# A change to a kernel

A Trainium2 kernel in raw Bass. Each change is traced through the code before it is run; then its result is given, and at the end why.

## The inputs

From the reference program:

~~~python
D_MODEL = 1024
BATCH = 1
SEQ = 256
DEPTH = 2
CHUNK = 64
Q_BLOCK = 128
N_MIXERS = 2
EPS = 1e-6
A_HEADS = 8
A_LAT = 128
IDX_HEADS = 8
IDX_DIM = 64
TOPK_MAX = 256
A_Q_COLS = A_HEADS * A_LAT
A_IN_COLS = A_Q_COLS + A_LAT + IDX_HEADS * IDX_DIM + IDX_DIM + IDX_HEADS
B_HEADS = D_MODEL // 256
B_DK = D_MODEL // B_HEADS
B_DV = 2 * B_DK
B_IN_COLS = 2 * D_MODEL + 2 * (B_HEADS * B_DV)
ROPE_BASE = 10000.0
D_FF = 2816
CONV_W = 3
N_A = (DEPTH + N_MIXERS - 1) // N_MIXERS
N_B = DEPTH // N_MIXERS
DEPTH_2 = 1
D_INNER = 2 * D_MODEL
SSD_HEAD_DIM = 64
SSD_HEADS = D_INNER // SSD_HEAD_DIM
SSD_GROUPS = 4
SSD_HEADS_PER_GROUP = SSD_HEADS // SSD_GROUPS
SSD_STATE = 128
CONV_WIDTH = 4
CHUNK_2 = 128
XBC_WIDTH = D_INNER + 2 * SSD_GROUPS * SSD_STATE
DT_MIN = 0.001
DT_MAX = 0.1
POOL_WINDOWS = (2, 4, 8, 16)
POOL_GROUPS = len(POOL_WINDOWS)
POOL_WIDTH = D_MODEL
POOL_GROUP_WIDTH = POOL_WIDTH // POOL_GROUPS
N_BRANCHES = 2
D_FF_2 = 4 * D_MODEL
N_MOD = 6
NORM_EPS = 1e-5
def setup_inputs(seed=0):
    out = dict(first_inputs(seed))
    for name, value in second_inputs(seed + 1).items():
        if name != "x":
            out[name + "_2"] = value
    return out
def setup_inputs(seed=0):
    import zlib
    import numpy as np
    out = dict(_drawn_inputs(seed))
    spreads = {}
    factors = {'a_q_g': 8.0,
     'a_k_g': 7.49,
     'b_out_g': 5.631,
     'f_conv_b': 4.674,
     'b_ada_2': 3.62,
     'norm_mix_w_2': 2.911,
     'conv_b_2': 36.677,
     'd_skip_2': 156.948,
     'ssd_norm_w_2': 5.224,
     'norm_mlp_w_2': 3.694}
    for name, (base, spread) in spreads.items():
        noise = np.random.default_rng([zlib.crc32(name.encode()), seed]).standard_normal(out[name].shape)
        drawn = base * np.exp(spread * noise) if base else spread * noise
        out[name] = __import__('jax').numpy.asarray(drawn.astype(out[name].dtype))
    for name, factor in factors.items():
        out[name] = (out[name] * factor).astype(out[name].dtype)
    return out
~~~

## The kernel

This version passes the check below. Parts that the changes do not touch are left out, as marked.

~~~python
from contextlib import ExitStack
import numpy as np
import concourse.bass as bass
from concourse import mybir
F32 = mybir.dt.float32
F32R = mybir.dt.float32r
BF16 = mybir.dt.bfloat16
ALU = mybir.AluOpType
ACT = mybir.ActivationFunctionType
AX = mybir.AxisListType
P = 128
SEQ, DM = 256, 1024
NT = DM // P
NB = SEQ // P
FF_PAIRS = 2816 // P
# ... lines 16 to 18 left out
GROUPS, GROUP_HEADS, SSD_HEADS, SSD_P = 4, 8, 32, 64
EPS_A, EPS_B = 1e-6, 1e-5
MASKED, TAKEN = -3.0e38, -3.3e38
SEEN = 384
# ... lines 23 to 31 left out
S_DT = S_FFN1 + 3 * FF_PAIRS
S_GRP = S_DT + 1
# ... lines 34 to 46 left out
COL, PARAMS = {}, 0
# ... lines 48 to 50 left out
_widths = [("ident", P), ("ones", P), ("halves", 2), ("dup", P), ("cos", SEQ), ("sin", SEQ), ("decay", HEADS_B * SEEN),
           ("admit", SEEN), ("tri", SEEN), ("ramp", 4 * 16)]
CC, CONSTS = {}, 0
for _name, _w in _widths:
    CC[_name] = CONSTS
    CONSTS += _w
def val(base, it=None, step=0):
# ... lines 58 to 60 left out
        self.eng, self.sem, self.n, self.it, self.per = eng, sem, 0, None, 0
# ... lines 62 to 66 left out
        self.it, self.per, self.start = it, per, self.n
    def leave(self, turns):
        assert self.n - self.start == self.per, (self.n - self.start, self.per)
        self.n, self.it, self.per = self.start + self.per * turns, None, 0
def build(nc, x, stream, ada, c_rows, params, consts, out):
    ctx = ExitStack()
    with ctx:
# ... lines 74 to 80 left out
        a_hi, a_lo = sb("a_hi", [P, NT, SEQ], F32R), sb("a_lo", [P, NT, SEQ], F32R)
# ... lines 82 to 91 left out
        par, con = sb("par", [P, PARAMS]), sb("con", [P, CONSTS])
# ... lines 93 to 100 left out
        arena = sb("arena", [P, ARENA])
        ps = ctx.enter_context(nc.psum_tensor("ps", [P, 8, 512], F32))
        top = [0]
        def area(*shape):
            n = int(np.prod(shape))
            piece = arena[:, top[0]:top[0] + n]
            top[0] += n
            assert top[0] <= ARENA, top[0]
            names = " ".join(f"d{i}" for i in range(len(shape)))
            if len(shape) == 1:
                return piece
            return piece.rearrange(f"p ({names}) -> p {names}", **{f"d{i}": s for i, s in enumerate(shape)})
        def const(name, n, rows=P, at=0):
            return con[0:rows, CC[name] + at:CC[name] + at + n]
        def pcol(name, at=0, rows=P, n=1):
            return par[0:rows, COL[name] + at:COL[name] + at + n]
        ident, ones = const("ident", P), const("ones", P)
# ... lines 118 to 123 left out
        a_hi_ready, a_ready = sem("a_hi_ready"), sem("a_ready")
# ... lines 125 to 140 left out
        def split_hi(act, s, it=None, ds=0):
# ... lines 142 to 145 left out
        def split_lo(dve, s, it=None, ds=0):
# ... lines 147 to 149 left out
        def slab_ready(pe, s, it=None, ds=0):
# ... lines 151 to 155 left out
        def slab_gemm(pe, s, o, hi, lo, it=None, ds=0, first=True, last=True, each=None):
            slab_ready(pe, s, it, ds)
            for k in range(NT):
                if each:
                    each(k)
                t = slice(k * P, (k + 1) * P)
                mm = mm3(pe, o, w_hi[:, s % RING, t], w_lo[:, s % RING, t], hi[:, k], lo[:, k],
                         first and k == 0, last and k == NT - 1)
            mm.then_inc(w_used, 1)
        def two_slabs(pe, s, outs, hi, lo, each):
            slab_ready(pe, s + 1)
            for k in range(NT):
                each(k)
                t = slice(k * P, (k + 1) * P)
                for i, o in enumerate(outs):
                    n = (s + i) % RING
                    mm = mm3(pe, o, w_hi[:, n, t], w_lo[:, n, t], hi[:, k], lo[:, k], k == 0, k == NT - 1)
                    if k == NT - 1:
                        mm.then_inc(w_used, 1)
        def both_slab(pe, s, bank, both, it=None, ds=0, first=True, last=True):
# ... lines 176 to 181 left out
        def down_slab(pe, s, hi, lo, first, last, it=None, ds=0):
# ... lines 183 to 226 left out
        def ready(s, base):
            def wait_on(pe):
                def each(k):
                    pe.wait_ge(s, base + k + 1)
                return each
            return wait_on
# ... lines 233 to 250 left out
        def row_root(act, r, sums, at, bank, n, eps, it=None):
            act.wait_ge(sums, at)
            act.activation(row_y, ps[:, bank, 0:SEQ], ACT.Abs_reciprocal_sqrt, bias=eps_cols[eps], scale=1.0 / n).then_inc(root_ready, 1)
        def row_inv(dve, step, r, bank, n, eps, o, done, it=None):
# ... lines 255 to 268 left out
        def vec_inv(dve, step, v, eps):
# ... lines 270 to 272 left out
            step(dve.tensor_scalar(diag[:, 0], ident, inv_tok[:, 0:1], None, ALU.mult))
            dve.tensor_scalar(diag[:, 1], ident, inv_tok[:, 1:2], None, ALU.mult).then_inc(diag_ready, 1)
        def act_prep_pair(act, v, j, g):
            for m in (2 * j, 2 * j + 1):
                if g:
                    act.wait_ge(res_ready, NT * v + m + 1)
                    act.activation(a_hi[:, m], res[:, m], ACT.Copy, scale=pcol(g, m)).then_inc(a_hi_ready, 1)
            act.wait_ge(res_ready, NT * v + 2 * j + 2)
            act.activation(sq[:, 2 * j:2 * j + 2], res[:, 2 * j:2 * j + 2], ACT.Square).then_inc(sq_ready, 2)
        def act_prep(act, v, m, g):
            act.wait_ge(res_ready, NT * v + m + 1)
            act.activation(a_hi[:, m], res[:, m], ACT.Copy, scale=pcol(g, m)).then_inc(a_hi_ready, 1)
# ... lines 285 to 288 left out
        def vec_prep(dve, v, m, g):
            dve.wait_ge(a_hi_ready, NT * v + m + 1)
            dve.scalar_tensor_tensor(out=a_lo[:, m], in0=res[:, m], scalar=pcol(g, m), in1=a_hi[:, m].bitcast(F32),
                                     op0=ALU.mult, op1=ALU.subtract).then_inc(a_ready, 1)
        def hi_ahead(act, s, it=None, ds=0):
            if s < SLABS:
                split_hi(act, s, it, ds)
        def lo_ahead(dve, s, it=None, ds=0):
            if s < SLABS:
                split_lo(dve, s, it, ds)
        def out_pe(pe, s0, two, hi, lo, taken, base, each=(None, None)):
            for m in range(NT):
# ... lines 301 to 303 left out
                if two:
                    slab_gemm(pe, s0 + 2 * m, o, hi, lo, last=False, each=None if m else each[0])
                    slab_gemm(pe, s0 + 2 * m + 1, o, hi[:, NT:2 * NT], lo[:, NT:2 * NT], first=False, each=None if m else each[1])
                else:
                    slab_gemm(pe, s0 + m, o, hi, lo, each=None if m else each[0])
# ... lines 309 to 343 left out
        def dot(dve, i, o, it=None, loads=0):
# ... lines 345 to 386 left out
        def attention_pe(pe):
# ... lines 388 to 393 left out
            for m in range(NT):
                if m in (0, 4):
                    pe.wait_ge(x_in if m == 0 else x_in_2, 16)
                for b in range(NB):
                    mm = pe.transpose(x_part(m)[:, b * P:(b + 1) * P], x_tok[:, b, m * P:(m + 1) * P], ident)
# ... lines 399 to 401 left out
            def operand(k):
                pe.wait_ge(a_ready, k + 1)
            def in_slab(n, each=None):
                slab_gemm(pe, n, ps[:, in_bank(n), 0:SEQ], a_hi, a_lo, each=each)
            def key_sums(n):
# ... lines 407 to 409 left out
                for b in range(NB):
# ... lines 411 to 413 left out
                    elif n == 1:
                        pe.matmul(ps[:, 6, 2 + b:3 + b], key_squares[0:IDX_DIM, 1, t], ones[0:IDX_DIM, 0:1], start=True, stop=True)
                        mm = pe.matmul(ps[:, 6, 32 + 8 * b:40 + 8 * b], kw_f[64:72, t], con[64:72, CC["ident"] + 64:CC["ident"] + 72],
# ... lines 417 to 457 left out
            for b in range(NB):
                mm = pe.transpose(ps[:, 2, b * P:(b + 1) * P], c_f[:, b * P:(b + 1) * P], ident)
# ... lines 460 to 487 left out
            def turn(h):
# ... lines 489 to 491 left out
                for c in range(3):
                    mm = pe.transpose(ps[:, 6, c * P:(c + 1) * P], prob[:, h % 2, c * P:(c + 1) * P], ident)
# ... lines 494 to 525 left out
        def attention_act(act):
# ... lines 527 to 531 left out
            def high(m):
                act.wait_ge(turned, m // 2 + 1)
                act.activation(a_hi[:, m], x_part(m), ACT.Copy, scale=pcol("mix_g0", m)).then_inc(a_hi_ready, 1)
# ... lines 535 to 550 left out
            def relu(n):
# ... lines 552 to 554 left out
                act.activation(rel[:, n % 2], ps[:, 4 + n % 2, :], ACT.Relu).then_inc(rel_ready, 1)
# ... lines 556 to 581 left out
            for b in range(NB):
                ins = act.activation(c_tok[:, b], ps[:, 2, b * P:(b + 1) * P], ACT.Copy, scale=inv_tok[:, b:b + 1])
# ... lines 584 to 605 left out
            def exps(h):
# ... lines 607 to 609 left out
                for b in range(NB):
                    act.activation(prob[:, h % 2, q_part[b]], logit[:, h % 2, q_part[b]], ACT.Exp, bias=low[:, h % 2, b:b + 1],
                                   scale=q_scale[:, b, h:h + 1], accum_out=mass[:, h % 2, b:b + 1]).then_inc(exp_ready, 1)
# ... lines 613 to 620 left out
            act.activation(table_probe[:, 2:3], ident[:, 0:1], ACT.Exp).then_inc(act_step, 1)
# ... lines 622 to 642 left out
        def attention_vec(dve, step):
# ... lines 644 to 646 left out
            def lower(m):
                dve.wait_ge(a_hi_ready, m // 2 * 2 + 2)
                dve.scalar_tensor_tensor(out=a_lo[:, m], in0=x_part(m), scalar=pcol("mix_g0", m), in1=a_hi[:, m].bitcast(F32),
                                         op0=ALU.mult, op1=ALU.subtract).then_inc(a_ready, 1)
# ... lines 651 to 673 left out
            for o, scale in ((inv_lat, 1.0 / LAT), (inv_idx, 1.0 / IDX_DIM), (inv_w, float((HEADS_A * IDX_DIM) ** -0.5))):
                ins = dve.scalar_tensor_tensor(out=o, in0=inv_tok[:, :], scalar=scale, in1=inv_tok[:, :], op0=ALU.mult, op1=ALU.mult)
# ... lines 676 to 683 left out
            for i in range(4):
                ins = dve.tensor_scalar(diag[:, i], ident, rs_root[:, i:i + 1], inv_tok[:, i % 2:i % 2 + 1], ALU.mult, ALU.mult)
# ... lines 686 to 802 left out
        def ffn_pe(pe, L, s0, v):
            def up_half(p, half, it=None, each=None):
                if p >= 2:
                    pe.wait_ge(f["up_out"], val(2 * FF_PAIRS * L + 2 * (p - 2) + half + 1, it, 2 * UNROLL))
                slab_gemm(pe, pair_at(s0, p) + half, ps[:, 6 - 2 * (p % 2) + half, 0:SEQ], a_hi, a_lo, it, 3 * UNROLL, each=each)
# ... lines 808 to 813 left out
            if L:
                up_half(0, 0, each=ready(a_ready, NT * v)(pe))
# ... lines 816 to 818 left out
            else:
                two_slabs(pe, s0, [ps[:, 6 + half, 0:SEQ] for half in range(2)], a_hi, a_lo, ready(a_ready, NT * v)(pe))
# ... lines 821 to 835 left out
        def ffn_act(act, L, s0, v, next_gain):
# ... lines 837 to 839 left out
            def tap(p, half, it=None):
# ... lines 841 to 843 left out
                act.activation(conv[:, p % 2, half], up[:, p % 2, half], ACT.Identity, bias=prm(p, 6 + half, it),
                               scale=prm(p, 3 * half + 2, it)).then_inc(f["tap"], 1)
# ... lines 846 to 853 left out
            def pair(p, it=None):
# ... lines 855 to 859 left out
                if p == 0:
                    norm_root(act, v, EPS_A)
                    act.activation(table_probe[:, 5 + L:6 + L], ident[:, 0:1], ACT.Silu).then_inc(act_step, 1)
# ... lines 863 to 1003 left out
        def retention_pe(pe):
            def v_slab(s, i, it):
                slab_ready(pe, s, it, HEAD)
                for kk in range(2):
                    k = 2 * i + kk
                    w = slice(kk * 512, (kk + 1) * 512)
                    for b in range(NB):
                        t = slice(b * P, (b + 1) * P)
                        mm = mm3(pe, ps[:, 4 + b, :], a_hi[:, k, t], a_lo[:, k, t], w_hi[:, s % RING, w], w_lo[:, s % RING, w],
# ... lines 1013 to 1033 left out
            def head(h, it=None):
                for j in range(12):
# ... lines 1036 to 1042 left out
                    elif h == 0 and j == 0:
                        two_slabs(pe, own, [ps[:, i, 0:SEQ] for i in range(2)], a_hi, a_lo, ready(a_ready, 2 * NT)(pe))
                    elif h or j > 1:
                        slab_gemm(pe, own, ps[:, j % 4, 0:SEQ], a_hi, a_lo, it, HEAD)
# ... lines 1047 to 1059 left out
            def tile_of(n):
                def each(k):
                    pe.wait_ge(y_operand, n + k + 1)
                return each
            out_pe(pe, S_BOUT, True, b_hi, b_lo, res_ready, 3 * NT, (tile_of(0), tile_of(NT)))
        def retention_act(act):
            def head(h, it=None):
# ... lines 1067 to 1069 left out
                for j in range(12):
# ... lines 1071 to 1074 left out
                    if j == 7:
                        act.wait_ge(w_used, val(s + 1, it, HEAD))
                        for b in range(NB):
                            act.activation(v_tok[:, b], ps[:, 4 + b, :], ACT.Copy, scale=inv_tok[:, b:b + 1]).then_inc(v_ready, 1)
# ... lines 1079 to 1094 left out
        def retention_vec(dve, step):
# ... lines 1096 to 1104 left out
            def head(h, it=None):
# ... lines 1106 to 1112 left out
                for j in range(12):
# ... lines 1114 to 1126 left out
                    if j == 7:
                        dve.wait_ge(qk_ready, per_head(1, 1, h, it))
                        dve.tensor_tensor(decayed, ps[:, 7, 0:SEEN], const("decay", SEEN) if it is None else con[:, bass.ds(it * SEEN + CC["decay"] + SEEN * h, SEEN)],
# ... lines 1130 to 1169 left out
        mlp_shift = mod[:, MOD[5][1]:MOD[5][1] + NT].unsqueeze(2).broadcast_to((P, NT, 2))
        def mix_shift(m):
            return mod[:, m:m + 1]
        def mod_act(act):
            def gain(m):
                act.wait_ge(res_ready, NT * 4 + m + 1)
                act.activation(gained[:, m], res[:, m], ACT.Copy, scale=eff_scale[:, 0, m:m + 1]).then_inc(gained_ready, 1)
# ... lines 1177 to 1182 left out
            for m in range(NT):
                act.wait_ge(scaled_ready, m + 1)
                act.activation(a_hi[:, m], gained[:, m], ACT.Identity, bias=mix_shift(m)).then_inc(a_hi_ready, 1)
        def mod_vec(dve, step):
# ... lines 1187 to 1193 left out
            def scale(m):
                dve.wait_ge(gained_ready, m + 1)
                dve.tensor_tensor(gained[:, m], gained[:, m], inv[:, :], ALU.mult).then_inc(scaled_ready, 1)
            def low(m):
                dve.wait_ge(a_hi_ready, NT * 4 + m + 1)
                dve.scalar_tensor_tensor(out=a_lo[:, m], in0=gained[:, m], scalar=mix_shift(m), in1=a_hi[:, m].bitcast(F32),
                                         op0=ALU.add, op1=ALU.subtract).then_inc(a_ready, 1)
            scale(0)
            scale(1)
            for m in range(NT):
                if m + 2 < NT:
                    scale(m + 2)
                low(m)
        GRP = 12
        top[0] = 0
        u_f = area(NT, SEQ)
        cv = area(6, SEQ)
        z_s = area(4, SEQ)
        inv_s = area(SEQ)
        tail = top[0]
        x_tok2 = area(NB, 512)
        y_seen = area(4 * SEQ + 2 * SEEN)
        y_f = y_seen[:, 0:4 * SEQ].rearrange("p (a t) -> p a t", a=4)
        seen = [y_seen[:, c:c + SEEN] for c in (4 * SEQ, 4 * SEQ + SEEN, 0, SEEN)]
        cum_rows = nc.dram_tensor("cum_rows", (GROUPS, GROUP_HEADS * SEQ), F32, kind="Internal").ap()
        cum_all = c_hi.bitcast(F32)
        cb = area(SEEN)
        cum = area(SEQ)
        dt_tok, cum_tok = area(NB, SSD_HEADS), area(NB, SSD_HEADS)
# ... lines 1223 to 1229 stand in the diff
        gates = area(2 * NT, SEQ)
        top[0] = 0
        merged = area(2, SEQ)
        part, low_part = area(2, 2, SEQ), area(2, 2, SEQ)
        assert top[0] <= tail
        win = [cv[:, 0:2], cv[:, 2:4]]
        dt_x_ready, dt_e_ready, decay_a, dt_ready = sem("dt_x_ready"), sem("dt_e_ready"), sem("decay_a"), sem("dt_ready")
        tap_done, conv_done, act_done, z_done, u_done = (sem(n) for n in ("tap_done", "conv_done", "act_done", "z_done", "u_done"))
        cb_ready, cb_masked, own_ready, own_copied = sem("cb_ready"), sem("cb_masked"), sem("own_ready"), sem("own_copied")
        x_turned, x_tok_ready = sem("x_turned"), sem("x_tok_ready")
        rows_stored, rows_landed, first_gaps, gap_ready, exp_done, seen_ready, y_done = (
            sem(n) for n in ("rows_stored", "rows_landed", "first_gaps", "gap_ready", "exp_done", "seen_ready", "y_done"))
        yz_ready, ysq_ready, ysum_ready, inv_s_ready = (sem(n) for n in ("yz_ready", "ysq_ready", "ysum_ready", "inv_s_ready"))
        z_silu, yn_ready, yhi_ready, yssd_ready = sem("z_silu"), sem("yn_ready"), sem("yhi_ready"), sem("yssd_ready")
        gate_ready, pooled_ready, pooled_hi, pooled_operand = (sem(n) for n in ("gate_ready", "pooled_ready", "pooled_hi", "pooled_operand"))
        pw_ready, pw_hi, pw_operand = sem("pw_ready"), sem("pw_hi"), sem("pw_operand")
        parts_ready, merged_ready, merged_hi, merged_operand = (sem(n) for n in ("parts_ready", "merged_ready", "merged_hi", "merged_operand"))
        low_parts, parts_gated = sem("low_parts"), sem("parts_gated")
        POOL_AT = (1, 4, 6, 9)
        def gate_at(m):
            return S_GATE + m + (2 if m >= GATES_FIRST else 0)
        def in_group(n, per, g, it):
            return val(n + per * g, it, per)
# ... lines 1253 to 1259 stand in the diff
                elif 2 <= j < 4 and g:
                    pe.wait_ge(u_done, in_group(j - 1, 2, g - 1, it))
                elif 4 <= j < 10:
                    pe.wait_ge(conv_done, in_group(j - 3, 6, g, it))
                elif j >= 10:
                    pe.wait_ge(z_done, in_group(j - 9, 4, g, it))
                slab_gemm(pe, S_GRP + GRP * g + j, ps[:, j % 4, 0:SEQ], a_hi, a_lo, it, GRP)
            def tail_sums(g, it):
                pe.wait_ge(sq_added, in_group(ADDED_SSD + 2, 2, g, it))
                pe.matmul(ps[:, 5, 0:SEQ], ones, sq[:, 0], start=True, stop=True).then_inc(ysum_ready, 1)
            def group(g, it=None):
                def products():
                    if g:
                        pe.wait_ge(yz_ready, in_group(1, 1, g - 1, it))
                    else:
                        pe.wait_ge(dt_x_ready, 1)
                    pe.wait_ge(act_done, in_group(2, 6, g, it))
                    for b in range(NB):
                        mm = pe.matmul(ps[:, 4, b * SEQ:b * SEQ + SEQ - b * P], cv[:, 0, b * P:(b + 1) * P], cv[:, 1, b * P:SEQ],
                                       start=True, stop=True)
                    mm.then_inc(cb_ready, 1)
                def turn_steps():
                    pe.wait_ge(dt_x_ready, 1)
                    for b in range(NB):
                        mm = pe.matmul(ps[:, 5, SSD_HEADS * b:SSD_HEADS * (b + 1)], dt_x[0:SSD_HEADS, b * P:(b + 1) * P],
                                       con[0:SSD_HEADS, CC["ident"]:CC["ident"] + SSD_HEADS], start=True, stop=True)
                    mm.then_inc(own_ready, 1)
                def running():
                    pe.wait_ge(dt_x_ready, 3)
                    pe.matmul(ps[0:SSD_HEADS, 5, SEQ:2 * SEQ], dt_tok[:, 0], steps, start=True, stop=False)
                    pe.matmul(ps[0:SSD_HEADS, 5, SEQ + P:2 * SEQ], dt_tok[:, 1], steps[:, 0:P], start=False, stop=True).then_inc(own_ready, 1)
# ... lines 1291 to 1298 stand in the diff
                    if g:
                        pe.wait_ge(inv_s_ready, in_group(1, 1, g - 1, it))
                    else:
                        pe.wait_ge(own_copied, 1)
                    for b in range(NB):
                        for t in range(4):
                            mm = pe.transpose(ps[:, 5 + b, t * P:(t + 1) * P], cv[:, 2 + t, b * P:(b + 1) * P], ident)
                        mm.then_inc(x_turned, 1)
                def head_pair(q):
                    pe.wait_ge(seen_ready, in_group(2 * q + 2, 8, g, it))
                    if q == 0:
                        pe.wait_ge(x_tok_ready, in_group(2, 2, g, it))
                    if q == 2:
                        pe.wait_ge(cb_masked, in_group(1, 1, g, it))
                    pair = (2 * q, 2 * q + 1)
                    o = [ps[SSD_P * i:SSD_P * (i + 1), 7 if q < 2 else 4, (q % 2) * SEQ:(q % 2 + 1) * SEQ] for i in range(2)]
                    for i, j in enumerate(pair):
                        pe.matmul(o[i], x_tok2[:, 0, j * SSD_P:(j + 1) * SSD_P], seen[j % 4][:, 0:SEQ], start=True, stop=False)
                    for i, j in enumerate(pair):
# ... lines 1318 to 1324 stand in the diff
                        products()
                    if j == 0 and not g:
                        turn_steps()
                    if j == 3 and not g:
                        running()
                    if j == 4 and not g:
                        own()
                    if j == 6:
                        turn()
                    if j >= 8:
                        head_pair(j - 8)
            group(0)
            with pe.Fori(0, GROUPS - 1) as it:
                group(1, it)
            def pools():
                pe.wait_ge(pooled_operand, GROUPS)
                pe.wait_ge(yssd_ready, GROUPS)
                for a in range(2):
                    s = S_POOL + a
                    slab_ready(pe, s)
                    for n in range(4):
                        for k in range(2):
                            t = slice((2 * n + k) * P, (2 * n + k + 1) * P)
                            i = 4 * a + 2 * (n // 2) + k
                            mm = mm3(pe, ps[:, 4 + 2 * a + n // 2, (n % 2) * SEQ:(n % 2 + 1) * SEQ], w_hi[:, s % RING, t], w_lo[:, s % RING, t],
                                     c_hi[:, i], c_lo[:, i], k == 0, k == 1)
                    mm.then_inc(w_used, 1)
            for m in range(2 * NT):
# ... lines 1353 to 1360 left out
                slab_gemm(pe, gate_at(m), ps[:, m % 4, 0:SEQ], a_hi, a_lo)
# ... lines 1362 to 1366 left out
            def merge_tile(m, it=None):
# ... lines 1368 to 1373 left out
                else:
                    slab_gemm(pe, s, ps[:, bank, 0:SEQ], b_hi, b_lo, last=False)
                    slab_gemm(pe, s + 1, ps[:, bank, 0:SEQ], b_hi[:, NT:2 * NT], b_lo[:, NT:2 * NT], first=False)
                    slab_gemm(pe, s + 2, ps[:, bank + 1, 0:SEQ], c_hi, c_lo)
# ... lines 1378 to 1382 left out
            out_pe(pe, S_WOUT, False, a_hi, a_lo, res_ready, 5 * NT, (ready(merged_operand, 0)(pe),))
        def ssd_act(act):
            mod_act(act)
            act.activation(c_hi_wide[:, :, SEQ:SEQ + 2], mlp_shift, ACT.Copy).then_inc(shift_hi, 1)
            hi_ahead(act, S_DT + 4)
            act.activation(neg_a[0:SSD_HEADS, :], pcol("a_log", 0, SSD_HEADS), ACT.Exp).then_inc(decay_a, 1)
            def tail(j, g, it):
                if j == 1:
                    act.wait_ge(yz_ready, in_group(1, 1, g, it))
                    act.activation(sq[:, 0:4], z_s, ACT.Square).then_inc(ysq_ready, 1)
                if j == 3:
                    row_root(act, RS_SSD + g, ysum_ready, in_group(1, 1, g, it), 5, 512, EPS_B, it)
                if j == 6:
                    act.wait_ge(yn_ready, in_group(1, 1, g, it))
                    o = slice(4 * g, 4 * g + 4) if it is None else bass.ds(it * 4 + 4 * g, 4)
                    act.activation(b_hi[:, o], y_f, ACT.Copy).then_inc(yhi_ready, 1)
            def group(g, it=None):
                def prm(t, j):
                    c = COL["grp"] + 38 * g + 5 * t + j
                    return par[:, c:c + 1] if it is None else par[:, bass.ds(it * 38 + c, 1)]
                def used(j):
                    act.wait_ge(w_used, val(S_GRP + GRP * g + j + 1, it, GRP))
                def silu(j):
                    act.wait_ge(conv_done, in_group(j + 1, 6, g, it))
                    act.activation(cv[:, j], cv[:, j], ACT.Silu).then_inc(act_done, 1)
                def gaps(k):
                    for b in range(NB):
# ... lines 1410 to 1417 stand in the diff
                    else:
# ... lines 1419 to 1432 stand in the diff
                    act.wait_ge(z_done, in_group(4, 4, g, it))
                    act.activation(z_s, z_s, ACT.Silu).then_inc(z_silu, 1)
                for j in range(GRP):
                    if g and j != 6:
                        tail(j, g - 1, it)
# ... lines 1438 to 1446 stand in the diff
                        gate_silu()
                    used(j)
                    if j < 6:
                        act.activation(cv[:, j], ps[:, j % 4, 0:SEQ], ACT.Identity, bias=prm(j, 4), scale=prm(j, 3)).then_inc(tap_done, 1)
                        if j == 0 and not g:
                            act.wait_ge(dt_x_ready, 2)
                            act.activation(dt_e, dt_e, ACT.Exp, scale=-1.0).then_inc(dt_e_ready, 1)
                    elif j < 10:
                        act.activation(z_s[:, j - 6], ps[:, j % 4, 0:SEQ], ACT.Copy).then_inc(z_done, 1)
                    else:
                        o = u_f[:, 2 * g + j - 10] if it is None else u_f[:, bass.ds(it * 2 + 2 * g + j - 10, 1)].rearrange("p a t -> p (a t)")
                        act.activation(o, ps[:, j % 4, 0:SEQ], ACT.Copy).then_inc(u_done, 1)
                    if 1 <= j < 6:
                        silu(j - 1)
            group(0)
            with act.Fori(0, GROUPS - 1) as it:
                group(1, it)
            def pools():
                for a in range(2):
                    hi_ahead(act, S_POOL + a + 4)
                    act.wait_ge(w_used, S_POOL + a + 1)
                    for n in range(4):
                        act.activation(sq[:, 4 * a + n], ps[:, 4 + 2 * a + n // 2, (n % 2) * SEQ:(n % 2 + 1) * SEQ], ACT.Copy,
                                       scale=pcol("pool_scale", 4 * a + n)).then_inc(pw_ready, 1)
                    act.wait_ge(pw_ready, 4 * a + 4)
                    act.activation(c_hi[:, 4 * a:4 * a + 4], sq[:, 4 * a:4 * a + 4], ACT.Copy).then_inc(pw_hi, 1)
            for m in range(2 * NT):
                if m == GATES_FIRST:
                    pools()
                tail(m, GROUPS - 1, None)
# ... lines 1477 to 1483 left out
                    act.wait_ge(pooled_ready, g + 1)
                    act.activation(c_hi[:, 2 * g:2 * g + 2], win_of(g), ACT.Copy).then_inc(pooled_hi, 1)
            def merge_tile(m, it=None):
                for n in range(3):
                    split_hi(act, S_MERGE + 3 * m + n + 4, it, 6)
                if m < NT - 1:
                    act.wait_ge(w_used, val(S_MERGE + 3 * m + 3, it, 6))
                    for n in range(2):
                        ins = act.activation(low_part[:, m % 2, n], ps[:, 2 * (m % 2) + n, SEQ:2 * SEQ], ACT.Copy)
                    ins.then_inc(low_parts, 1)
                act.wait_ge(merged_ready, val(m + 1, it, 2))
                o = a_hi[:, m] if it is None else a_hi[:, bass.ds(it * 2 + m, 1)].rearrange("p a t -> p (a t)")
                act.activation(o, merged[:, m % 2], ACT.Copy).then_inc(merged_hi, 1)
            with act.Fori(0, NT // 2 - 1) as it:
                for m in range(2):
                    merge_tile(m, it)
            for m in range(NT - 2, NT):
                merge_tile(m)
            load_root_table(act, 5)
            for m in range(NT):
                hi_ahead(act, S_WOUT + m + 4)
                act.wait_ge(res_ready, NT * 5 + m + 1)
                act.activation(c_hi[:, m], res[:, m], ACT.Copy, scale=eff_scale[:, 1, m:m + 1]).then_inc(a_hi_ready, 1)
                square(act, 5, m)
        def win_of(g):
# ... lines 1509 to 1514 stand in the diff
            lo_ahead(dve, S_DT + 3)
            h = slice(0, SSD_HEADS)
            dve.wait_ge(w_used, S_DT + 1)
            dve.tensor_scalar(dt_x[h], ps[h, 4, 0:SEQ], pcol("dt_bias", 0, SSD_HEADS), None, ALU.add).then_inc(dt_x_ready, 1)
            def steps_by_token():
                dve.wait_ge(own_ready, 1)
                step(dve.tensor_copy(dt_s, ps[:, 5, 0:2 * SSD_HEADS]))
                dve.scalar_tensor_tensor(out=dt_e, in0=dt_s, scalar=-1.0, in1=dt_s, op0=ALU.mult, op1=ALU.max).then_inc(dt_x_ready, 1)
            def softplus():
                dt = dt_tok.rearrange("p b h -> p (b h)")
                dve.wait_ge(dt_e_ready, 1)
                step(dve.tensor_scalar(dt_z, dt_e, 2.0, None, ALU.add))
                step(dve.reciprocal(dt_z, dt_z))
                step(dve.tensor_tensor(dt_z, dt_z, dt_e, ALU.mult))
                step(dve.tensor_tensor(dt_e, dt_z, dt_z, ALU.mult))
                step(dve.tensor_scalar(dt, dt_e, 1.0 / 15, None, ALU.mult))
                for n in range(13, 1, -2):
                    step(dve.scalar_tensor_tensor(out=dt, in0=dt, scalar=1.0 / n, in1=dt_e, op0=ALU.add, op1=ALU.mult))
                step(dve.scalar_tensor_tensor(out=dt, in0=dt, scalar=1.0, in1=dt_z, op0=ALU.add, op1=ALU.mult))
                step(dve.tensor_scalar(dt, dt, 2.0, None, ALU.mult))
                dve.scalar_tensor_tensor(out=dt, in0=dt_s, scalar=0.0, in1=dt, op0=ALU.max, op1=ALU.add).then_inc(dt_x_ready, 1)
            def rows():
                dve.wait_ge(own_ready, 2)
                dve.wait_ge(decay_a, 1)
                dve.tensor_scalar(cum[h, :], ps[h, 5, SEQ:2 * SEQ], neg_a[h, 0:1], -1.0, ALU.mult, ALU.mult).then_inc(dt_ready, 1)
# ... lines 1540 to 1542 left out
            def skip(t, g, it):
                dve.wait_ge(y_done, in_group(4 * (t // 2) + 4, 8, g, it))
                step(dve.scalar_tensor_tensor(out=cv[:, 2 + t], in0=cv[:, 2 + t], scalar=prm(30 + t, g, it),
                                              in1=ps[:, 4 if t // 2 else 7, (t % 2) * SEQ:(t % 2 + 1) * SEQ], op0=ALU.mult, op1=ALU.add))
            def tail(j, g, it):
                if j == 0:
                    skip(2, g, it)
                    skip(3, g, it)
                    dve.wait_ge(z_silu, in_group(1, 1, g, it))
                    dve.tensor_tensor(z_s, cv[:, 2:6], z_s, ALU.mult).then_inc(yz_ready, 1)
                if j == 2:
                    dve.wait_ge(ysq_ready, in_group(1, 1, g, it))
                    add_four(dve, ADDED_SSD + 2 * g, 2, it)
                if j == 3:
                    row_inv(dve, step, RS_SSD + g, 5, 512, EPS_B, inv_s, inv_s_ready, it)
                if j == 6:
                    dve.wait_ge(inv_s_ready, in_group(1, 1, g, it))
                    for t in range(4):
                        ins = dve.scalar_tensor_tensor(out=y_f[:, t], in0=z_s[:, t], scalar=prm(34 + t, g, it), in1=inv_s,
                                                       op0=ALU.mult, op1=ALU.mult)
                    ins.then_inc(yn_ready, 1)
                if j == 7:
                    dve.wait_ge(yhi_ready, in_group(1, 1, g, it))
                    o = slice(4 * g, 4 * g + 4) if it is None else bass.ds(it * 4 + 4 * g, 4)
                    dve.tensor_tensor(b_lo[:, o], y_f, b_hi[:, o].bitcast(F32), ALU.subtract).then_inc(yssd_ready, 1)
            def group(g, it=None):
                def heads_of(c, n=1):
                    return slice(c, c + n) if it is None else bass.ds(it * GROUP_HEADS + GROUP_HEADS * g + c, n)
                def gaps(k):
                    if k == 2:
                        dve.wait_ge(rows_landed, in_group(16, 16, g, it))
                    if k == 2 and g:
                        dve.wait_ge(yssd_ready, in_group(1, 1, g - 1, it))
                    if k >= 4:
                        dve.wait_ge(y_done, in_group(k - 3, 8, g, it))
                    for b in range(NB):
                        c = slice(0, SEQ) if b == 0 else slice(SEQ, SEEN)
                        dve.tensor_scalar(seen[k % 4][:, c], cum_all[:, k, b * P:SEQ], cum_tok[:, b, heads_of(k)], 0.0,
                                          ALU.subtract, ALU.min).then_inc(gap_ready, 1)
                def weighted(k0):
                    for k in (k0, k0 + 1):
                        dve.wait_ge(exp_done, in_group(k + 1, 8, g, it))
                        dve.tensor_tensor(seen[k % 4], seen[k % 4], cb, ALU.mult).then_inc(seen_ready, 1)
                for j in range(GRP):
                    if g and j != 7:
# ... lines 1588 to 1593 stand in the diff
                            ins = dve.scalar_tensor_tensor(out=cv[:, j, n:SEQ], in0=ps[:, j % 4, 0:SEQ - n], scalar=prm(5 * j + 3 - n, g, it),
                                                           in1=cv[:, j, n:SEQ], op0=ALU.mult, op1=ALU.add)
# ... lines 1596 to 1608 stand in the diff
                    if j == 7:
                        for b in range(NB):
                            dve.wait_ge(x_turned, in_group(b + 1, 2, g, it))
                            dve.tensor_tensor(x_tok2[:, b].rearrange("p (h d) -> p h d", h=GROUP_HEADS),
                                              ps[:, 5 + b, :].rearrange("p (h d) -> p h d", h=GROUP_HEADS),
                                              dt_tok[:, b, heads_of(0, GROUP_HEADS)].unsqueeze(2).broadcast_to((P, GROUP_HEADS, SSD_P)), ALU.mult).then_inc(x_tok_ready, 1)
                    if g and j == 7:
                        tail(j, g - 1, it)
                    if j > 8:
                        weighted(2 * (j - 8))
                    if j in (9, 10):
                        gaps(2 * (j - 7))
                        gaps(2 * (j - 7) + 1)
                    if j >= 7:
                        split_lo(dve, S_GRP + GRP * g + j + 3, it, GRP)
                    if j == 7:
                        weighted(0)
                        gaps(2)
                        gaps(3)
                    if j == 11:
                        skip(0, g, it)
                        skip(1, g, it)
                        split_lo(dve, S_GRP + GRP * g + j + 4, it, GRP)
            group(0)
            with dve.Fori(0, GROUPS - 1) as it:
                step.enter(it, 18)
                group(1, it)
            step.leave(GROUPS - 1)
            dve.wait_ge(u_done, 2 * GROUPS)
# ... lines 1638 to 1670 left out
            for m in range(2 * NT):
                if m == GATES_FIRST:
                    pools()
                tail(m, GROUPS - 1, None)
# ... lines 1675 to 1680 left out
            def merge_tile(m, it=None):
# ... lines 1682 to 1701 left out
                lo, hi = (x[:, m] if it is None else x[:, bass.ds(it * 2 + m, 1)].rearrange("p a t -> p (a t)") for x in (a_lo, a_hi.bitcast(F32)))
# ... lines 1703 to 1710 left out
            def lower(m):
                dve.wait_ge(a_hi_ready, NT * 5 + m + 1)
                dve.scalar_tensor_tensor(out=c_lo[:, m], in0=res[:, m], scalar=eff_scale[:, 1, m:m + 1], in1=c_hi[:, m].bitcast(F32),
                                         op0=ALU.mult, op1=ALU.subtract).then_inc(a_ready, 1)
# ... lines 1715 to 1744 left out
        def mlp_pe(pe):
            def up_tile(n, it=None, each=None):
                slab_gemm(pe, up_at(n), ps[:, 4 + n % 3, 0:SEQ + 2], c_hi_wide, c_lo_wide, it, 6, each=each)
# ... lines 1748 to 1762 left out
            def turn_res(r):
                b, half = r // 2, r % 2
                for m in range(4):
                    mm = pe.transpose(ps[:, r, m * P:(m + 1) * P], res[:, 4 * half + m, b * P:(b + 1) * P], ident)
# ... lines 1767 to 1769 left out
            up_tile(0, each=ready(a_ready, 5 * NT)(pe))
# ... lines 1771 to 1795 left out
        def mlp_act(act):
            def relu_of(n, it=None):
# ... lines 1798 to 1800 left out
                act.activation(relu[:, n % 3], up_m[:, n % 3], ACT.Relu, bias=up_shift[:, n % 3:n % 3 + 1]).then_inc(relu_ready, 1)
# ... lines 1802 to 1830 left out
            for b in range(NB):
# ... lines 1832 to 1836 left out
                act.activation(result[:, b, 0:512], result[:, b, 0:512], ACT.Copy, scale=inv_end[:, b:b + 1]).then_inc(half_0_ready, 1)
        def mlp_vec(dve, step):
# ... lines 1839 to 1869 left out
            dve.wait_ge(rows_landed, ROWS_LANDED + 32)
# ... lines 1871 to 1896 left out
        def _(sp):
            sp.dma_start(con[:, 0:P], consts[:, 0:P]).then_inc(small_in, 16)
# ... lines 1899 to 1924 left out
            sp.dma_start(con[:, P:CC["cos"]], consts[:, P:CC["cos"]]).then_inc(ones_in, 16)
            load_range(2, RING)
            load_range(RING, RING + 2)
            sp.dma_start(const("admit", SEEN), consts[:, CC["admit"]:CC["tri"]]).then_inc(admit_in, 16)
            load_range(RING + 2, S_AOUT)
            sp.dma_start(con[:, CC["cos"]:CC["admit"]], consts[:, CC["cos"]:CC["admit"]]).then_inc(tables_in, 16)
            sp.dma_start(con[:, CC["tri"]:CONSTS], consts[:, CC["tri"]:CONSTS]).then_inc(tables_in, 16)
# ... lines 1932 to 1964 left out
        def _(pool):
            ada_loads(pool)
            pool.wait_ge(dt_ready, 1)
            pool.dma_start(cum_rows.rearrange("g (h t) -> (g h) t", t=SEQ), cum[0:SSD_HEADS, :]).then_inc(rows_stored, 16)
            pool.wait_ge(rows_stored, 16)
            for g in range(GROUPS):
                if g:
                    pool.wait_ge(first_gaps, 4 * g)
                    pool.wait_ge(gap_ready, 12 * g)
                pool.dma_start(cum_all, cum_rows[g:g + 1].rearrange("a (h t) -> a h t", t=SEQ).broadcast_to((P, GROUP_HEADS, SEQ))).then_inc(rows_landed, 16)
# ... lines 1975 to 1979 left out
            pool.dma_start(gate_row, row_cols[0:1].broadcast_to((P, DM))).then_inc(rows_landed, 16)
            pool.dma_start(final_row, row_cols[1:2].broadcast_to((P, DM))).then_inc(rows_landed, 16)
# ... lines 1982 to 2000 left out
def _stream(a):
# ... lines 2002 to 2022 left out
    out.append(_tiles(np.concatenate([dt, np.zeros((DM, P - SSD_HEADS), dt.dtype)], axis=1)))
# ... lines 2024 to 2044 left out
def _params(a):
    cols = np.zeros((P, PARAMS), np.float32)
    def put(name, rows, at=0):
        rows = np.asarray(rows)
        cols[:rows.shape[-1], COL[name] + at:COL[name] + at + rows.shape[0]] = rows.T
# ... lines 2050 to 2076 left out
def _consts():
    c = np.zeros((P, CONSTS), np.float32)
    i, t = np.arange(P), np.arange(SEQ)
    def put(name, x):
        c[:x.shape[0], CC[name]:CC[name] + x.shape[1]] = x
    put("ident", np.eye(P))
# ... lines 2083 to 2091 left out
    for h in range(HEADS_B):
        d = np.where(gap >= 0, np.exp(np.maximum(gap, 0) * log_gamma[h]), 0.0) * 256.0 ** -0.5
        c[:, CC["decay"] + SEEN * h:CC["decay"] + SEEN * (h + 1)] = d
# ... lines 2095 to 2100 left out
    for g in range(4):
        win = 2 ** (g + 1)
        c[:, CC["ramp"] + 16 * g:CC["ramp"] + 16 * (g + 1)] = win / np.minimum(np.arange(16) + 1, win)
    return c
_OUT = (1, SEQ, DM)
def kernel(**inputs):
# ... lines 2107 to 2109 left out
    arrays = {"x": a["x"][0], "stream": _stream(a),
              "ada": np.ascontiguousarray(a["w_ada_2"][0].T).reshape(ADA_TILES, P, DM),
              "c_rows": np.broadcast_to(a["c_2"], (P, DM)).copy(), "params": _params(a), "consts": _consts()}
# ... lines 2113 to 2118 left out
~~~

## The check

Each version is built for the chip and then run in the instruction-level simulator with its race detector on. The run must end, and the outputs must be finite and agree with the reference within bounds. A version can fail by a data race, a semaphore race, a deadlock, NaN or inf, wrong values, a read of memory that it has not written, or a refusal by the build. The simulator fills memory that was never written with NaN and refuses most reads of bytes that still belong to an earlier tile.

## Change 1, to the kernel above

~~~diff
--- before.py
+++ after.py
@@ -1223,7 +1223,7 @@
         neg_a = area(1)
         end = top[0]
         top[0] = tail + 2 * 512
-        dt_x, steps = area(SEQ), area(SEQ)
+        dt_x, steps, head_row = area(SEQ), area(SEQ), area(2, P)
         dt_s, dt_e, dt_z = (area(2 * SSD_HEADS) for _ in range(3))
         assert top[0] <= tail + 1024 + 4 * SEQ
         top[0] = tail
@@ -1253,7 +1253,7 @@
         def ssd_pe(pe):
             for k in range(NT):
                 sum_squares(pe, 4, k)
-            slab_gemm(pe, S_DT, ps[:, 4, 0:SEQ], a_hi, a_lo, each=ready(a_ready, 4 * NT)(pe))
+            two_slabs(pe, S_DT, [ps[:, 4, 0:SEQ], ps[:, 0, 0:SEQ]], a_hi, a_lo, ready(a_ready, 4 * NT)(pe))
             def slab(j, g, it):
                 if j < 2 and g:
                     pe.wait_ge(z_done, in_group(j + 3, 4, g - 1, it))
@@ -1291,8 +1291,10 @@
                 def own():
                     pe.wait_ge(dt_ready, 1)
                     for b in range(NB):
-                        mm = pe.matmul(ps[:, 5, SSD_HEADS * (2 + b):SSD_HEADS * (3 + b)], cum[0:SSD_HEADS, b * P:(b + 1) * P],
-                                       con[0:SSD_HEADS, CC["ident"]:CC["ident"] + SSD_HEADS], start=True, stop=True)
+                        pe.matmul(ps[:, 5, SSD_HEADS * (2 + b):SSD_HEADS * (3 + b)], cum[0:SSD_HEADS, b * P:(b + 1) * P],
+                                  con[0:SSD_HEADS, CC["ident"]:CC["ident"] + SSD_HEADS], start=True, stop=True)
+                    for k in range(2):
+                        mm = pe.matmul(ps[:, 7, k * SEQ:(k + 1) * SEQ], head_row[0:SSD_HEADS, k], cum[0:SSD_HEADS, :], start=True, stop=True)
                     mm.then_inc(own_ready, 1)
                 def turn():
                     pe.wait_ge(act_done, in_group(6, 6, g, it))
@@ -1318,7 +1320,8 @@
                         pe.matmul(o[i][:, P:SEQ], x_tok2[:, 1, j * SSD_P:(j + 1) * SSD_P], seen[j % 4][:, SEQ:SEEN],
                                   start=False, stop=True).then_inc(y_done, 1)
                 for j in range(GRP):
-                    slab(j, g, it)
+                    if j or g:
+                        slab(j, g, it)
                     if j == 2 and g:
                         tail_sums(g - 1, it)
                     if j == 4:
@@ -1410,8 +1413,8 @@
                         c = slice(0, SEQ) if b == 0 else slice(SEQ, SEEN)
                         h = GROUP_HEADS * g + k
                         h = slice(h, h + 1) if it is None else bass.ds(it * GROUP_HEADS + h, 1)
-                        act.activation(seen[k % 4][:, c], cum_all[:, k, b * P:SEQ], ACT.Relu, bias=cum_tok[:, b, h],
-                                       scale=-1.0).then_inc(first_gaps, 1)
+                        row = cum_all[:, k, b * P:SEQ] if g else ps[:, 7, k * SEQ + b * P:(k + 1) * SEQ]
+                        act.activation(seen[k % 4][:, c], row, ACT.Relu, bias=cum_tok[:, b, h], scale=-1.0).then_inc(first_gaps, 1)
                 def exps(k):
                     if k < 2:
                         act.wait_ge(first_gaps, in_group(2 * k + 2, 4, g, it))
@@ -1419,14 +1422,13 @@
                         act.wait_ge(gap_ready, in_group(2 * k - 2, 12, g, it))
                     act.activation(seen[k % 4], seen[k % 4], ACT.Exp, scale=-1.0 if k < 2 else 1.0).then_inc(exp_done, 1)
                 def first_distances():
-                    act.wait_ge(rows_landed, in_group(16, 16, g, it))
-                    if not g:
+                    if g:
+                        act.wait_ge(rows_landed, in_group(16, 16, g, it))
+                    else:
                         act.wait_ge(own_copied, 1)
                     gaps(0)
                     gaps(1)
                 def decays(k):
-                    if k == 0 and not g:
-                        first_distances()
                     exps(k)
                     exps(k + 1)
                 def gate_silu():
@@ -1438,9 +1440,10 @@
                     split_hi(act, S_GRP + GRP * g + j + 4, it, GRP)
                     if j == 6:
                         silu(5)
-                    if g and j == 6:
+                    if j == 6:
                         first_distances()
-                        tail(j, g - 1, it)
+                        if g:
+                            tail(j, g - 1, it)
                     if 7 <= j < 11:
                         decays(2 * (j - 7))
                     if j == 10:
@@ -1509,6 +1512,7 @@
             return win[g % 2]
         def ssd_vec(dve, step):
             dve.tensor_scalar(steps, const("tri", SEQ), -1.0, None, ALU.is_gt)
+            dve.tensor_copy(head_row[0:SSD_HEADS], con[0:SSD_HEADS, CC["ident"]:CC["ident"] + 2].unsqueeze(2).broadcast_to((SSD_HEADS, 2, P)))
             mod_vec(dve, step)
             dve.wait_ge(shift_hi, 1)
             dve.tensor_tensor(c_lo_wide[:, :, SEQ:SEQ + 2], mlp_shift, c_hi_wide[:, :, SEQ:SEQ + 2].bitcast(F32), ALU.subtract).then_inc(shift_ready, 1)
@@ -1588,6 +1592,8 @@
                         tail(j, g - 1, it)
                     if j < 7 and not (g and j == 1):
                         split_lo(dve, S_GRP + GRP * g + j + (4 if g and j == 0 else 3), it, GRP)
+                    if not g and j == 0:
+                        steps_by_token()
                     if j < 6:
                         dve.wait_ge(tap_done, in_group(j + 1, 6, g, it))
                         for n in range(1, 4):
@@ -1596,13 +1602,13 @@
                             if n < 3:
                                 step(ins)
                         ins.then_inc(conv_done, 1)
-                    if not g and j in (0, 1, 3):
-                        {0: steps_by_token, 1: softplus, 3: rows}[j]()
+                    if not g and j in (0, 2):
+                        {0: softplus, 2: rows}[j]()
                     if j == 5:
                         dve.wait_ge(cb_ready, in_group(1, 1, g, it))
                         dve.scalar_tensor_tensor(out=cb, in0=const("tri", SEEN), scalar=-1.0, in1=ps[:, 4, 0:SEEN],
                                                  op0=ALU.is_gt, op1=ALU.mult).then_inc(cb_masked, 1)
-                    if j == 5 and not g:
+                    if j == 4 and not g:
                         dve.wait_ge(own_ready, 3)
                         dve.tensor_copy(cum_tok.rearrange("p b h -> p (b h)"), ps[:, 5, 64:128]).then_inc(own_copied, 1)
                         dve.wait_ge(own_copied, 1)
~~~

### Trace

**Step 1, the hunks in order.**
- 1223: `head_row = area(2, P)` goes between `steps` and `dt_s`, in the overlay on `y_seen`.
- 1253: `slab_gemm` of S_DT becomes `two_slabs` on S_DT and S_DT+1 = S_GRP, banks 4 and 0.
- 1291: `own` adds two matmuls into bank 7; the `own_ready` increment moves to the last one.
- 1318: PE skips `slab(0, 0)`.
- 1410: ACT `gaps` reads bank 7 when g is 0.
- 1419 and 1438: group 0 drops its `rows_landed` wait in `first_distances`, which runs at j = 6 instead of j = 7.
- 1509: DVE fills `head_row`.
- 1588 and 1596: `steps_by_token` goes before the j = 0 taps, `softplus` to j = 0, `rows` to j = 2, the `cum_tok` copy to j = 4.

**Step 2, space and overlay.** Relative to tail+1024, `dt_x` is 0..256, `steps` 256..512, `head_row` 512..768, `dt_s` 768..832, `dt_e` 832..896 and `dt_z` 896..960. The assert allows 1024. `seen[2]` is 0..384 and `seen[3]` is 384..768, so `seen[3]` now lies over all of `head_row`. Is `head_row` still being read when DVE writes `seen[3]`? The readers are the bank 7 matmuls, the last of which raises `own_ready` to 3. DVE passes `dve.wait_ge(own_ready, 3)` at j = 4 and writes `seen[3]` at j = 7. `dt_x` and `steps` are covered by the same value, because PE matmuls complete in program order.

**Step 3, first write of `head_row`.** The source `con[0:32, ident:ident+2].unsqueeze(2)` is [32,2,1], broadcast to [32,2,128]; the destination has the same shape. Element [p,k,m] is 1 where p = k. In arena columns, tail is 2048+1536+1024+256 = 4864, so `head_row` is 6400..6656. `steps`, at 6144..6400, is written at the same moment. Could an earlier phase, or `gained`, still use 6400..6656? The placement of `gained` and of the feed-forward buffers is left out. The printed lines show neither a clash nor its absence, so a small residue stays open.
PE reads `head_row` after `dt_ready`, raised by a much later instruction on the FIFO DVE queue, so the write comes before the read.

**Step 4, `two_slabs`.** It calls `slab_ready(pe, s + 1)` only; splits go in slab order, so that covers S_DT too. Are the S_GRP splits made without needing `w_used` S_DT+1? The next ones printed are `hi_ahead(act, S_DT + 4)` and `lo_ahead(dve, S_DT + 3)`, so S_DT+1 comes earlier on both queues. The ring size and split waits are left out, but S_DT+1's split precedes S_DT+3's, which does not need S_DT finished in the old order either.
At k = 7 the i = 0 group raises `w_used` to S_DT+1, and then i = 1 raises it to S_DT+2 = S_GRP+1. DVE waits S_DT+1 and reads bank 4 while PE finishes in bank 0: different banks. ACT's `used(0)` wants S_GRP+1, which the second increment supplies. Skipping only `slab(0, 0)` keeps the count exact; `group(1, it)` has g = 1 and still runs j = 0.
Is bank 0 free earlier? The first matmul waits `a_ready` 4·NT+1, which depends on `inv`, hence on all residual tiles and so on all earlier output reads. The norm-sum bank, wherever it is, has been read by then as well.

**Step 5, start of group 0.** PE: `turn_steps` waits `dt_x_ready` 1 and raises `own_ready` to 1. DVE at j = 0: `split_lo(S_GRP+3)`, then `steps_by_token` waits `own_ready` 1 and gives `dt_x_ready` 2. PE reaches `turn_steps` with no new slab needed. ACT at j = 0: splits S_GRP+4, `used(0)`, `tap_done` 1, then waits `dt_x_ready` 2 and raises `dt_e_ready`. DVE taps need `tap_done` 1, then `softplus` needs `dt_e_ready` 1. ACT reaches it without anything DVE does after `steps_by_token`, so no cycle forms.
The unstepped `dt_e` write and ACT's in-place Exp are ordered by `dt_x_ready` 2 and `dt_e_ready`. The `dt_s` copy was stepped.

**Step 6, `rows` at j = 2.** It waits `own_ready` 2, which `running` gives after `slab(3)`. DVE has split lo for S_GRP+3, +4 and +5 at j = 0, 1 and 2, so `slab(3)` is fed. `slab(2)` and `slab(3)` wait on `u_done` only when g. `running` needs `dt_x_ready` 3, given at DVE j = 0. ACT's silu(0) and silu(1) need `conv_done` 1 and 2, both already raised. The chain moves. `running` writes bank 5 only after DVE's read of it ended with `dt_x_ready`.

**Step 7, `own` and the copy at j = 4.** PE j = 4: `slab(4)` wants `conv_done` 1; `products` wants `act_done` 2, from silu(0) and silu(1); `own` wants `dt_ready` 1, given at DVE j = 2. DVE j = 4 first needs `tap_done` 5, whose ACT predecessor silu(2) needs `conv_done` 3. Then `own_ready` reaches 1+1+1 = 3. No part of this waits on the copy itself.
`turn`, which next writes bank 5, waits `own_copied` 1. The `cb` read of bank 4 stays at j = 5.

**Step 8, the new matmul.** The stationary operand is [32,128], the moving one [32,256], both fp32 in SBUF from partition 0, and the output is 256 columns per half of bank 7. Output row m is `cum[k, t]` for every m. The second `start=True` clears bits over the bank but not data, as the Trainium skill's page on PSUM says, and nothing accumulates onto the first half afterwards. All 32 rows of `cum` are written, so a zero weight meets no NaN.

**Step 9, ACT reads of bank 7.** For k = 1, b = 1 the slice is 384:512, 128 wide, matching SEQ:SEEN. Heads 0 and 1 belong to group 0, so values equal the `cum_all` rows. `relu(cum_tok - row)` is unchanged. ACT may read a PSUM operand with a [P,1] SBUF bias.
Ordering in: `own_copied` 1 follows `own_ready` 3, hence both bank 7 matmuls.
Ordering out: PE next writes bank 7 in `head_pair(0)`, waiting `seen_ready` 2. That needs `exp_done` 2, and `exps(1)` waits `first_gaps` 4, all four bank 7 reads. The skill's bank × quadrant collision rule is met because the reads are complete.
Earlier readers of bank 7 ended before `a_ready`, as in step 4.

**Step 10, the dropped `rows_landed` wait.** Group 0's ACT no longer touches `cum_all`. DVE `gaps(2)` still waits `rows_landed` 16. Pool reloads `cum_all` after `first_gaps` 4 and `gap_ready` 12, both counts unchanged. `seen[0]` and `seen[1]` lie at tail+2048 onward, beyond the dt scratch. At ACT j = 6, silu(5) needs `conv_done` 6, raised after the j = 4 copy in DVE order, so the `own_copied` wait cannot stall.
`decays(0)` at j = 7 still finds its gaps for every group. The `step.enter(it, 18)` count concerns group 1 only, and its steps are untouched.

**Step 11, weighing.** No fault was found in counts, shapes or bank orders. The riskiest new access is ACT's read of bank 7 ahead of `head_pair(0)`, closed by `act.wait_ge(first_gaps, in_group(2 * k + 2, 4, g, it))` through `exp_done` and `seen_ready`. The open residue is an unseen tenant of arena columns 6400..6656 at the early `head_row` write. The forecast is a pass.

Verdict before the run: it passes the check (chance of passing: 86 in 100).

### Result

The version failed with a data race.

~~~text
RaceCondition: Single-core race (core 0)
READ(arena) without proper synchronization with prior op WRITE(arena) which is DVE instruction #1143, but this READ is only synchronized with DVE instructions through #1142.
Prior Instruction I-10505 : DVE TensorScalarPtr wait:S[cb_ready]>=1 out=[dt.float32@arena_set+7680:[[9180, 128], [1, 384]]] in=[dt.float32@con_set+2818:[[3266, 128], [1, 384]], -1, dt.float32@ps_set+2048:[[4096, 128], [1, 384]]] op0=AluOpType.is_gt reverse0=False op1=AluOpType.mult reverse1=False apply_transpose=False is_tensor_scalar_addr=False is_scalar_tensor_tensor=True is_tensor_tensor_scan=False negate_second_output=False  update:S[cb_masked]++1
Current Instruction I-10515 : DVE TensorTensor wait:S[exp_done]>=1 out=[dt.float32@arena_set+6912:[[9180, 128], [1, 384]]] in=[dt.float32@arena_set+6912:[[9180, 128], [1, 384]], dt.float32@arena_set+7680:[[9180, 128], [1, 384]]] op=AluOpType.mult  update:S[seen_ready]++1
~~~

## Trying a fix

The message names a DVE read of `cb` (arena+7680) by `weighted(0)`, I-10515, behind the DVE write of `cb` at j = 5, #1143, which raises `cb_masked`. The read's engine is synchronized only through #1142. Queue order does not order that read after the write. Before the change, the `cum_tok` copy at j = 5 followed the `cb` write, and `dve.wait_ge(own_copied, 1)` covered both. The line `if j == 4 and not g:` moved this wait ahead of the write. `exp_done` 1 brings in only `conv_done` 6, from ACT's silu(5), raised just before `cb`. Later groups are covered by `yhi_ready` through `yn_ready`. A repair must make DVE wait for the `cb` write before `weighted(0)`; waiting on `cb_masked` there keeps the early copy. Later `weighted` calls follow it.

~~~diff
--- before.py
+++ after.py
@@ -1629,4 +1629,5 @@
                         split_lo(dve, S_GRP + GRP * g + j + 3, it, GRP)
                     if j == 7:
+                        dve.wait_ge(cb_masked, in_group(1, 1, g, it))
                         weighted(0)
                         gaps(2)
~~~

`cb_masked` is raised once per group by the `cb` write itself, so the new wait orders #1143 before every multiply by `cb`. The increment comes earlier in the same queue and needs nothing later, so no cycle forms; the next group's increment follows the wait. The wait adds no `step`, so the count of 18 stays. `cum_tok`, `dt_tok` and the scratch under `seen[2]` and `seen[3]` remain covered by `own_copied`. A fault hidden later in the run is the remaining risk. Chance of passing: 90 in 100.

The patched version passed the check.

The pass confirms that a DVE wait on `cb_masked` before `weighted(0)` cures the reported race and that no second fault follows in the check; the patched version was not run on a chip. Group 0 needs the wait. In the later groups `tail(7)` has already covered the mask, so there it adds no order. No part of the change is given up, and the printed lines show no other place to mend.

## Why change 1 failed

The rule, from the message, is that DVE queue order alone does not order a read after a write: the writer's completion has to reach DVE through a wait or an explicit drain. Before the change, DVE's own `dve.wait_ge(own_copied, 1)` stood behind the mask at j = 5 and supplied that.

The wait on `cb_masked` restores a true completion edge. On a chip (not run), the Trainium skill's VectorE page says one intervening DVE op removes the stale read. The `x_tok2` products stand between the two, so by that measurement a stale read would not be expected there.

The trace in hindsight. Step 7 went wrong. It followed the copy to j = 4 and closed with "The `cb` read of bank 4 stays at j = 5". It treated the mask only as a reader of PSUM, not as the writer of `cb`. It also treated the moved block only as a producer for ACT and PE, and never asked what the DVE self-wait had ordered behind it.

Listing DVE's queue from j = 5 to j = 7 shows the gap: before the patched version, the only printed wait on `cb_masked` was PE's at `q == 2`.

Step 10 checked `decays(0)` but not its DVE consumer, and step 11's "No fault was found" rests on that omission. The arena offsets in steps 2 and 3 agree with the message: `seen[0]` at 6912 gives a tail of 4864, and `head_row` at 6400.

To carry over. When a block holding an engine's wait on its own semaphore moves earlier, list the same-engine writes it used to follow. For each one, find another completion wait before its first reader, separately for the peeled first group and the loop.
